# A change to a kernel

A Trainium2 kernel in raw Bass. Each change is traced through the code before it is run; then its result is given, and at the end why.

## The inputs

From the reference program:

~~~python
D_MODEL = 1024
BATCH = 1
SEQ = 1024
DEPTH = 1
BRANCH_WIDTH = D_MODEL // 2
HEAD_DIM = 64
N_BRANCH = 4
CONV_WIDTH_A = BRANCH_WIDTH
CONV_K = 3
NSA_HEADS = BRANCH_WIDTH // HEAD_DIM
NSA_KV_GROUPS = 2
NSA_REP = NSA_HEADS // NSA_KV_GROUPS
NSA_WIDTH = NSA_HEADS * HEAD_DIM
KV_WIDTH = NSA_KV_GROUPS * HEAD_DIM
CMP_BLOCK = 32
CMP_STRIDE = 16
SLC_BLOCK = 64
SLC_TOPN = 16
WIN = 512
Q_BLOCK = 128
NEG = -1e30
FORCE = 1e6
POOL_WINDOWS = (2, 4, 8, 16)
POOL_GROUPS = len(POOL_WINDOWS)
POOL_GROUP_DIM = BRANCH_WIDTH // POOL_GROUPS
POOL_WIDTH = BRANCH_WIDTH
SGU_CHUNK = 128
SGU_GROUPS = 4
SGU_WIDTH = BRANCH_WIDTH
SGU_GROUP_DIM = SGU_WIDTH // SGU_GROUPS
D_FF = 2816
FF_CONV_K = 3
RMS_EPS = 1e-6
IN_SPLITS = (CONV_WIDTH_A, CONV_WIDTH_A, CONV_WIDTH_A, NSA_WIDTH, 6 * KV_WIDTH, 3 * NSA_HEADS,
             POOL_WIDTH, 2 * SGU_WIDTH, N_BRANCH * D_MODEL)
N_IN = sum(IN_SPLITS)
kernel_name = 'hybrid_gated_parallel_mixer'
_drawn_inputs = setup_inputs
def setup_inputs(seed: int = 0) -> dict:
    key = jax.random.key(seed)
    k = jax.random.split(key, 20)
    f32 = jnp.float32
    nrm = lambda kk, shape: jax.random.normal(kk, shape, f32)
    L = DEPTH
    return {
        'x': nrm(k[0], (BATCH, SEQ, D_MODEL)),
        'norm1_g': 1.0 + 0.1 * nrm(k[1], (L, D_MODEL)),
        'w_in': nrm(k[2], (L, D_MODEL, N_IN)) * D_MODEL ** -0.5,
        'conv_a_w': nrm(k[3], (L, CONV_K, CONV_WIDTH_A)) * CONV_K ** -0.5,
        'qk_norm_g': 1.0 + 0.1 * nrm(k[4], (L, 4, HEAD_DIM)),
        'cmp_pe': 0.5 * nrm(k[5], (L, 2, CMP_BLOCK, HEAD_DIM)),
        'cmp_w1': nrm(k[6], (L, 2, CMP_BLOCK * HEAD_DIM, HEAD_DIM)) * (CMP_BLOCK * HEAD_DIM) ** -0.5,
        'cmp_w2': nrm(k[7], (L, 2, HEAD_DIM, HEAD_DIM)) * HEAD_DIM ** -0.5,
        'pool_w': nrm(k[8], (L, POOL_GROUPS, POOL_GROUP_DIM, POOL_GROUP_DIM)) * POOL_GROUP_DIM ** -0.5,
        'pool_scale': 1.0 + 0.1 * nrm(k[9], (L, POOL_WIDTH)),
        'sgu_norm_g': 1.0 + 0.1 * nrm(k[10], (L, SGU_WIDTH)),
        'sgu_w': nrm(k[11], (L, SGU_GROUPS, SGU_CHUNK, SGU_CHUNK)) * SGU_CHUNK ** -0.5,
        'sgu_b': 1.0 + 0.1 * nrm(k[12], (L, SGU_GROUPS, SGU_CHUNK)),
        'w_branch': nrm(k[13], (L, N_BRANCH, BRANCH_WIDTH, D_MODEL)) * BRANCH_WIDTH ** -0.5,
        'w_o': nrm(k[14], (L, D_MODEL, D_MODEL)) * D_MODEL ** -0.5,
        'norm2_g': 1.0 + 0.1 * nrm(k[15], (L, D_MODEL)),
        'w_up': nrm(k[16], (L, D_MODEL, 2 * D_FF)) * D_MODEL ** -0.5,
        'conv_ff_w': nrm(k[17], (L, FF_CONV_K, D_FF)) * FF_CONV_K ** -0.5,
        'w_down': nrm(k[18], (L, D_FF, D_MODEL)) * D_FF ** -0.5,
    }
def setup_inputs(seed=0):
    import zlib
    import numpy as np
    out = dict(_drawn_inputs(seed))
    spreads = {}
    factors = {'qk_norm_g': 8.0, 'sgu_norm_g': 2.76}
    for name, (base, spread) in spreads.items():
        noise = np.random.default_rng([zlib.crc32(name.encode()), seed]).standard_normal(out[name].shape)
        drawn = base * np.exp(spread * noise) if base else spread * noise
        out[name] = __import__('jax').numpy.asarray(drawn.astype(out[name].dtype))
    for name, factor in factors.items():
        out[name] = (out[name] * factor).astype(out[name].dtype)
    return out
~~~

## The kernel

This version passes the check below. Parts that the changes do not touch are left out, as marked.

~~~python
from contextlib import ExitStack
import numpy as np
import concourse.bass as bass
from concourse import mybir
ALU = mybir.AluOpType
ACT = mybir.ActivationFunctionType
F32 = mybir.dt.float32
I32 = mybir.dt.int32
F32R = mybir.dt.float32r
BF16 = mybir.dt.bfloat16
AX = mybir.AxisListType.X
P = 128
S = 1024
DM = 1024
BW = 512
HD = 64
GROUPS = 2
REP = 4
CMP_STRIDE = 16
CMP_BLOCK = 32
WIN = 512
# ... lines 22 to 26 left out
TT = S // P
KT = DM // P
# ... lines 29 to 32 left out
CW = NCMP + 1
# ... lines 34 to 63 left out
        self.eng, self.sem, self.n, self.base, self.at = eng, sem, 0, 0, 0
    def enter(self, i, per_turn):
        self.base, self.at, self.per_turn = i * per_turn, self.n, per_turn
# ... lines 67 to 81 left out
def after(eng, semaphore, base, n):
    if n > 0:
        eng.wait_ge(semaphore, base + n)
PAIRS = ([("gate", b, m) for b in (1, 0) for m in (0, 2, 4, 6)]
# ... lines 86 to 95 left out
    return sum(not plain(v) for v in range(u))
def pair_product(u):
    return sum(8 if plain(v) else 7 for v in range(u))
def pair_operand(u):
    return sum(4 if plain(v) else 7 for v in range(u))
PRODUCTS = [(u, j) for u in range(ALL) for j in range(8 if plain(u) else 7)]
OPERANDS = [(u, i) for u in range(ALL) for i in range(4 if plain(u) else 7)]
GATE_PRODUCTS, GATE_OPERANDS = pair_product(NPAIR), pair_operand(NPAIR)
# ... lines 104 to 106 left out
def operands_at(k):
    first, end = (4, GATE_OPERANDS) if k <= GATE_PRODUCTS else (GATE_OPERANDS + 4, len(OPERANDS))
# ... lines 109 to 114 left out
TILE_ORDER = [list(range(TT - 1, -1, -1)), list(range(TT))]
NTILES = GROUPS * TT
EARLY = 8
EARLY_TILE = NTILES - EARLY // 2
LAST = NTILES - 1
KEYS_0 = 3
HIGH_LAST, HEADS_LAST = 4, 6
COMPRESS_FILL = {7: (0,), 8: (1,), 9: (2,), 10: (3,)}
SILU_1, SECOND_1, VALUES_1, TURN_1, KEYS_1 = 11, 14, 14, 17, 17
def attention_tasks():
    tasks = []
    for g in range(GROUPS):
        for i in TILE_ORDER[g]:
            first = max(0, i - WIN // P)
            tasks.append((i, "slc", 0, (i + 1) * P, i + 1, g))
            tasks.append((i, "win", first * P, (i + 1 - first) * P, i + 1 - first, g))
            tasks.append((i, "cmp", 0, CW, 1, g))
    return tasks
def attention_pieces(keys):
    pieces = []
    for c in range(0, keys, HALF):
        w = min(HALF, keys - c)
        heads = min(REP, HALF // w)
        heads = REP if heads == REP else 2 if heads >= 2 else 1
        pieces += [(r, heads, c, w) for r in range(0, REP, heads)]
    return pieces
# ... lines 141 to 147 stand in the diff
    first_unit = [units.index((n, 0)) for n in range(len(tasks))]
    last_unit = [first_unit[n] + tasks[n][4] - 1 for n in range(len(tasks))]
# ... lines 150 to 165 stand in the diff
            if last + LAG + 1 == u:
                slot["turn"] = n
            if last + LAG + 2 == u and n % 3 == 2:
                slot["sum"] = n // 3
            if last + LAG + 3 == u and n % 3 == 2:
# ... lines 171 to 181 stand in the diff
        piece_end[n] = at + 1
    assert piece_end[0] == EARLY
    wide = [n for n, t in enumerate(tasks) if t[3] > HALF]
    both_at, BOTH = {n: k for k, n in enumerate(wide)}, len(wide)
    BRANCH = {"cmp": 0, "slc": 1, "win": 2}
    with ExitStack() as ctx:
        def place(name, at_kb, shape, dt):
            return nc.alloc_sbuf_tensor_at(name, shape, dt, offset=SBUF_BASE + int(at_kb * KB))
# ... lines 190 to 193 left out
        outg_h = [place(f"outg_h{g}", at, [P, 2, S], F32R) for g, at in enumerate((64, 162))]
        outg_l = [place(f"outg_l{g}", at, [P, 2, S], F32R) for g, at in enumerate((72, 170))]
# ... lines 196 to 200 left out
        raw = place("raw", 96, [P, 2, 1024], F32)
        kv_raw = [place(f"kv_raw{g}", at, [P, 4, 12 * HD], F32) for g, at in enumerate((190, 80))]
        wp_h = place("wp_h", 104, [P, KT, PW], F32R)
        wp_l = place("wp_l", 104 + KT * PW * 4 / KB, [P, KT, PW], F32R)
# ... lines 205 to 211 stand in the diff
        q_ring = [place(f"q_tile{t}", at, [P, REP, P], F32R) for t, at in enumerate(
            (SBUF_LOW + 8.125, SBUF_LOW + 10.125, 100, 102, 96, 98, 191.25, 193.25))]
        kAB = [place(f"kAB{g}", at, [P, 4, S], F32R) for g, at in enumerate((162, 80))]
        v_h = [place(f"v_h{g}", at, [P, 2, TT, HD + 1], F32R) for g, at in enumerate((178, SBUF_LOW))]
        v_l = [place(f"v_l{g}", at + 4.0625, [P, 2, TT, HD + 1], F32R) for g, at in enumerate((178, SBUF_LOW))]
# ... lines 217 to 220 left out
        qkn = place("qkn", 201.25, [P, 6, HD], F32)
        ones = place("ones", 186.25, [P, P], F32R)
        h1 = [place(f"h1{g}", at, [HD, 2, CW], F32) for g, at in enumerate((SBUF_LOW + 12.125, 197.5))]
# ... lines 224 to 314 left out
        ident = small("ident", [P, P])
# ... lines 316 to 340 left out
        bank = ctx.enter_context(nc.psum_tensor("bank", [P, 8, HALF], F32))
# ... lines 342 to 393 left out
        pcopy_done = sem("pcopy_done")
# ... lines 395 to 398 left out
        qkl_done = sem("qkl_done")
        qkT_done = sem("qkT_done")
        evq_done = sem("evq_done")
        evk_done = sem("evk_done")
        placed_done = sem("placed_done")
# ... lines 404 to 411 left out
        shift_done = sem("shift_done")
        s_done = sem("s_done")
        exp_done = sem("exp_done")
# ... lines 415 to 506 left out
        def q_tile(g, t):
            return q_ring[t][:, :, :] if g else qT[:, :, t * P:(t + 1) * P]
# ... lines 509 to 515 left out
        def unit_of_tile(g, t):
            return last_unit[3 * (g * TT + TILE_ORDER[g].index(t)) + 2]
# ... lines 518 to 579 left out
        def _(sp):
# ... lines 581 to 630 left out
            def pair_load(u):
                if u == NPAIR:
                    sp.wait_ge(pl_done, 2 + PIECE["ff"])
                elif u == NPAIR + 1:
# ... lines 635 to 641 stand in the diff
                    sp.wait_ge(pair_low, pair_operand(u - 2) + (4 if plain(u - 2) else 6))
                    if not plain(u - 2):
                        sp.wait_ge(pair_side, 4 * sevens(u - 2) + 4)
                kind, b, m = PAIRS[u]
                if kind == "gate":
                    columns = [COL_MERGE + b * DM + (m + a) * P for a in range(2)]
                elif kind == "taps":
                    columns = [(a + 1) * BW + m * P for a in range(2)]
                elif kind == "up":
# ... lines 651 to 653 left out
                source = w_up_k if kind == "up" else w_in_k
                for a, col in enumerate(columns):
                    sp.dma_start(pair_raw(u)[:, a, :].rearrange("p (k n) -> p k n", k=KT),
                                 source[:, :, col:col + P]).then_inc(pair_loaded[u % 2], 16)
            def pair_store(u):
                kind, b, m = PAIRS[u]
# ... lines 660 to 824 left out
            for step in range(SLOTS + 2, STEPS):
# ... lines 826 to 850 left out
                if step == 5 * MID + 8:
                    sp.wait_ge(post_done, 2 * sum(POSTS[:5]))
                    sp.dma_start(out_tiles[:, 0:4, :], x2[:, 0:4, :]).then_inc(out_done, 16)
            sp.wait_ge(post_done, 2 * sum(POSTS[:6]))
            sp.dma_start(out_tiles[:, 4:8, HALF:DM], x2[:, 4:8, HALF:DM]).then_inc(out_done, 16)
            for t in (4, 6):
                sp.wait_ge(post_done, 2 * sum(POSTS[:6]) + (t - 2) // 2)
# ... lines 858 to 860 left out
        def _(pool):
            nc.gpsimd.memset(ident[:, :], 0.0).then_inc(consts_made, 1)
# ... lines 863 to 880 left out
            nc.gpsimd.tensor_copy(identb[:, :], ident[:, :]).then_inc(consts_made, 1)
            def place_added(T):
# ... lines 883 to 887 left out
                nc.gpsimd.tensor_tensor(dup[:, T % 2, 8:10, :].rearrange("p j (h d) -> p j h d", h=2),
                                        raw_heads.unsqueeze(2).broadcast_to([P, 2, 2, HD]), pe_rows[:, :, :, :],
                                        ALU.add).then_inc(placed_done, 1)
            for m, c in enumerate(POOL_SPLITS):
                pool.wait_ge(wp_loaded[c], 16 * SPLIT_DMAS[c])
                nc.gpsimd.tensor_copy(wp_piece(wp_h, c), raw_piece(0, c)).then_inc(wph_pool, 1)
            for m, c in enumerate(POOL_SPLITS):
                pool.wait_ge(wph_pool, m + 1)
                nc.gpsimd.tensor_tensor(wp_piece(wp_l, c), raw_piece(0, c), wp_piece(wp_h, c).bitcast(F32),
                                        ALU.subtract).then_inc(wpl_pool, 1)
            for T in range(LAST):
                place_added(T)
            def make_shift(n):
# ... lines 901 to 917 stand in the diff
                    i = slot["sum"]
                    pool.wait_ge(gated, 3 * i + 3)
                    o = [o_gated[:, (3 * i + b) % 4, :] for b in range(3)]
                    nc.gpsimd.tensor_tensor(o[0], o[0], o[1], ALU.add).then_inc(pool_chain, 1)
                    pool.wait_ge(pool_chain, i + 1)
                    nc.gpsimd.tensor_tensor(o[0], o[0], o[2], ALU.add).then_inc(summed, 1)
            def pair_sides(u):
# ... lines 925 to 934 left out
                nc.gpsimd.tensor_tensor(side[1][:, :], r[2], r[3], ALU.add).then_inc(pair_side, 1)
# ... lines 936 to 991 left out
        def _(act):
# ... lines 993 to 1006 left out
            def high_x(t, half):
                act.wait_ge(xT_done if half else xT_first, t + 1)
                nc.scalar.activation(actT_h[:, 4 * half:4 * half + 4, t * P:(t + 1) * P], x_half(t, half),
                                     ACT.Copy).then_inc(xh_done if half else xh_first, 1)
            def high_weights(g, c):
# ... lines 1012 to 1014 left out
                nc.scalar.activation(wp_piece(wp_h, c), raw_piece(g, c), ACT.Copy).then_inc(wph_done, 1)
# ... lines 1016 to 1030 left out
            def evacuate_transposes(T):
                g, t = divmod(T, TT)
                act.wait_ge(qkT_done, T + 1)
                q_bank, _, c_bank, c_at = turned_heads(T)
# ... lines 1035 to 1042 left out
                nc.scalar.activation(kcT[HD:P, :, t * P + lo - CMP_STRIDE:(t + 1) * P - CMP_STRIDE],
                                     kc[HD:P, :, lo:P], ACT.Copy).then_inc(evq_done, 1)
# ... lines 1045 to 1056 left out
            def compressed_keys(g, step):
                act.wait_ge(compress_pe, step)
                nc.scalar.activation(kcAB[g][:, :, 0:NCMP], bank[:, compress_bank(g), 384:384 + 2 * CW].rearrange(
                    "p (a n) -> p a n", a=2)[:, :, 0:NCMP], ACT.Copy).then_inc(compress_act, 1)
            def projected(T):
# ... lines 1062 to 1065 left out
                nc.scalar.activation(proj[:, T % 2, QW:PW], bank[:, 2 * (T % 2) + 1, 0:PW - QW],
                                     ACT.Copy).then_inc(pcopy_done, 1)
# ... lines 1068 to 1070 left out
            def high_heads(T):
# ... lines 1072 to 1076 left out
                kd = d[:, 4:8, :].rearrange("p (t a) (u d) -> p t a u d", a=2, u=2)
# ... lines 1078 to 1081 left out
                nc.scalar.activation(v_h[g][:, :, t, 0:HD], pv[:, 3:6:2, :], ACT.Copy).then_inc(qkh_done, 1)
# ... lines 1083 to 1105 left out
            def pair_high_part(n):
                u, i = OPERANDS[n]
                act.wait_ge(pair_loaded[u % 2], 32 * (u // 2 + 1) + (LATE if u >= NPAIR else 0))
                if not plain(u) and i in (1, 2, 4, 6):
                    act.wait_ge(pair_side, 4 * sevens(u) + {1: 1, 2: 3, 4: 2, 6: 4}[i])
                if GATE_OPERANDS <= n < GATE_OPERANDS + 4:
                    act.wait_ge(mm_done, 2 + CHUNK["ff"])
# ... lines 1113 to 1122 stand in the diff
                if slot["n"] == KEYS_0 + 1:
                    compressed_keys(0, 3)
                if slot["n"] == HEADS_LAST:
                    evacuate_transposes(LAST)
                if slot["n"] == SILU_1:
                    compressed_sigmoid(1, 4)
                    act.wait_ge(glog_done, NTILES)
                    for g in range(GROUPS):
                        ins = nc.scalar.activation(glog[g][:, :, :], glog[g][:, :, :], ACT.Exp, scale=-1.0)
                    ins.then_inc(gate_done, 1)
                if slot["n"] == KEYS_1 + 1:
                    compressed_keys(1, 6)
                if UNITS - 4 <= slot["n"] < UNITS:
                    pair_high_part(slot["n"] - UNITS + 4)
# ... lines 1137 to 1148 stand in the diff
                    after(act, turned, 0, n - 1)
                    nc.scalar.activation(oT[:, n % 2, :], bank[0:HD + 1, 5 + n % 2, :], ACT.Copy).then_inc(evac_done, 1)
                if slot["final"] is not None:
                    i = slot["final"]
                    act.wait_ge(final_done, i + 1)
                    q0 = TILE_ORDER[i // TT][i % TT] * P
                    nc.scalar.activation(outg_h[i // TT][:, :, q0:q0 + P],
                                         bank[:, 2, 0:2 * P].rearrange("p (b n) -> p b n", b=2), ACT.Copy).then_inc(oh_done, 1)
# ... lines 1157 to 1181 left out
            def pair_seeded(u):
                act.wait_ge(pair_mm, pair_product(u) + 1)
                nc.scalar.activation(pair_bank(u, 1), pair_bank(u, 0), ACT.Copy).then_inc(pair_seed, 1)
            def pair_third(u):
# ... lines 1186 to 1191 left out
                nc.scalar.activation(pair_rest(u), pair_bank(u, 3), ACT.Copy).then_inc(pair_fe, 1)
            def high_difference(i, h, f, ready):
                for k in range(4):
                    act.wait_ge(diff_done, ready + k + 1)
                    if i == 3:
                        act.wait_ge(dl_done, 4 + k + 1)
                    nc.scalar.activation(h[:, k, :], f[:, k, :], ACT.Copy).then_inc(dh_done, 1)
            def high(m, slot, dst, src):
                act.wait_ge(piece_loaded[slot], (m // 2) * 16 + 16 if isinstance(m, int) else m)
                nc.scalar.activation(dst, src, ACT.Copy).then_inc(ph_done, 1)
            def high_ring(m, c):
                act.wait_ge(piece_loaded[m % 2], m // 2 * 16 + 16)
                act.wait_ge(mm_done, c + 1)
                nc.scalar.activation(ring_h[:, m % 2, :], raw[:, m % 2, :], ACT.Copy).then_inc(ph_done, 1)
            for k in range(7, GATE_PRODUCTS + 1):
# ... lines 1207 to 1239 left out
                elif PAIRS[u][0] == "taps" and j == 6:
# ... lines 1241 to 1246 left out
                    nc.scalar.activation(kept[2][:, :], pair_wide(u), ACT.Copy).then_inc(pair_act, 1)
                    act.wait_ge(pair_act, evacuations(u, 0) + 1)
                    act.sem_inc(taps_c, 1)
            def high_conv(q):
# ... lines 1251 to 1253 left out
                nc.scalar.activation(outa_h[:, q, :], conv_raw[q % 2][:, :], ACT.Copy).then_inc(obh_done, 1)
# ... lines 1255 to 1279 left out
            nc.scalar.activation(pool_wh[:, :, :], pool_w32[:, :, :], ACT.Copy).then_inc(poolw_h, 1)
# ... lines 1281 to 1284 left out
            for q in range(BK):
# ... lines 1286 to 1290 left out
                nc.scalar.activation(pool_p[:, q % 2, 16:], flat[:, (q % 2) * 1024:(q % 2 + 1) * 1024],
                        ACT.Copy).then_inc(poolp_done, 1)
# ... lines 1293 to 1297 left out
                nc.scalar.activation(pool_dh[:, :], pool_d[:, :], ACT.Copy).then_inc(pooldh_done, 1)
# ... lines 1299 to 1317 left out
            def gate_out(q):
                act.wait_ge(mix_done, q + 1)
                nc.scalar.activation(outb_h[:, q, :], sgu_u[:, q, :], ACT.Copy).then_inc(obh_done, 1)
            for q in range(BK):
                m, ck_ = PIECE["u"] + q, CHUNK["u"] + q
                high_ring(m + 1, ck_ + 1)
                if q == 1:
                    act.wait_ge(swT_done, 1)
                    nc.scalar.activation(sgu_wh[:, :, :], bank[:, 4, :].rearrange("p (g t) -> p g t", g=BK),
                            ACT.Copy).then_inc(swh_done, 1)
                for t in MIXED[q]:
# ... lines 1329 to 1331 left out
                    nc.scalar.activation(sgu_vh[:, t % 4, :], sgu_v[:, t, :], ACT.Copy).then_inc(vsh_done, 1)
# ... lines 1333 to 1341 left out
            for k in range(KT):
                act.wait_ge(acc_done, 2 + 3 * KT + k + 1)
                nc.scalar.activation(actT_h[:, k, :], merged[:, k, :], ACT.Copy).then_inc(mgh_done, 1)
# ... lines 1345 to 1358 left out
            def whole_tile(t):
# ... lines 1360 to 1364 left out
                nc.scalar.activation(t3_f[:, :, cols], turned_tile(4, t)[:, 4:8, :], ACT.Copy).then_inc(whole_done, 1)
# ... lines 1366 to 1376 left out
            def high_t(h, f, ready):
                for k in range(4):
                    act.wait_ge(diff_done, DIFFS + ready + k + 1)
                    nc.scalar.activation(h[:, k, :], f[:, k, :], ACT.Copy).then_inc(dh_done, 1)
            def step_highs(step):
# ... lines 1382 to 1387 left out
                nc.scalar.activation(left_h[:, step % SLOTS, :], left_raw[:, step % SLOTS, :], ACT.Copy).then_inc(step_high, 1)
# ... lines 1389 to 1393 left out
                nc.scalar.activation(right_h[:, step % SLOTS, :], block_of(RIGHT[m], p), ACT.Copy).then_inc(step_high, 1)
            for t in range(TT):
# ... lines 1396 to 1398 left out
                nc.scalar.activation(actT_h[:, :, t * P:(t + 1) * P], turned_tile(4, t), ACT.Copy).then_inc(xh_done, 1)
# ... lines 1400 to 1444 left out
        def _(dve):
# ... lines 1446 to 1470 left out
            def input_mean(t):
                dve.wait_ge(sq_done, t + 1)
                nc.vector.tensor_scalar(xa[:, t % 2, 0:1], ssq[:, t:t + 1], 1.0 / DM, EPS, ALU.mult,
                        ALU.add).then_inc(xa_done, 1)
# ... lines 1475 to 1510 left out
            def heads_squares(T):
                g, t = divmod(T, TT)
                dve.wait_ge(pcopy_done, T + 1)
# ... lines 1514 to 1522 left out
                nc.vector.tensor_scalar(qa[:, :], qt[:, :], 1.0 / HD, EPS, ALU.mult, ALU.add).then_inc(qa_done, 1)
# ... lines 1524 to 1530 left out
            def heads_normed(T):
# ... lines 1532 to 1534 left out
                nc.vector.tensor_tensor(qkn[:, 0:4, :], q, qy[:, 0:4].unsqueeze(2).broadcast_to([P, 4, HD]),
                        ALU.mult)
                ch.link(nc.vector.tensor_tensor(qkn[:, 4:6, :], k,
                        qy[:, 4:6].unsqueeze(2).broadcast_to([P, 2, HD]), ALU.mult))
                nc.vector.tensor_tensor(qkn[:, 0:4, :], qkn[:, 0:4, :],
                        gains[:, 0:1, :].broadcast_to([P, 4, HD]), ALU.mult)
                nc.vector.tensor_tensor(qkn[:, 4:6, :], qkn[:, 4:6, :], gains[:, 2:4, :],
                        ALU.mult).then_inc(qn_done, 1)
            def low_heads(T):
                g, t = divmod(T, TT)
                kv = proj[:, T % 2, QW:QW + 6 * HD].rearrange("p (t d) -> p t d", d=HD)
                dve.wait_ge(qkh_done, T + 1)
# ... lines 1547 to 1556 stand in the diff
                dve.wait_ge(rows_done, at + 1)
                after(dve, shift_done, 0, n - MAXIMA + 1)
                nc.vector.tensor_reduce(nmx[:, n % MAXIMA, c // HALF, r0:r0 + heads],
                                        bank[:, 7 if at < EARLY else at % 2, 0:heads * w].rearrange("p (r n) -> p r n", r=heads),
                                        AX, ALU.max, negate=True).then_inc(max_done, 1)
                if at + 1 == piece_end[n] and n in wide:
                    dve.wait_ge(max_done, at + 1)
                    nc.vector.tensor_tensor(nmx[:, n % MAXIMA, 0, :], nmx[:, n % MAXIMA, 0, :],
                                            nmx[:, n % MAXIMA, 1, :], ALU.min).then_inc(both_done, 1)
            def compressed_silu(g, rooted):
                dve.wait_ge(compress_act, rooted)
                h = h1[g][:, :, 0:NCMP]
                if g:
                    ch.link(nc.vector.tensor_scalar(h, h, 1.0, None, ALU.add))
# ... lines 1571 to 1612 left out
            def compressed_values(g, step):
# ... lines 1614 to 1621 left out
                nc.vector.tensor_scalar(xa[0:NCMP, 0, 0:1], xa[0:NCMP, 0, 3:4], 1.0 / HD, EPS, ALU.mult,
                        ALU.add).then_inc(compress_dve, 1)
# ... lines 1624 to 1642 left out
            dve.wait_ge(proj_done, NTILES)
            dve.wait_ge(placed_done, LAST)
# ... lines 1645 to 1649 left out
            def low_part(u, n, j):
                dve.wait_ge(pth_done, u + 1)
                nr = CW if tasks[n][1] == "cmp" else P
                nc.vector.tensor_tensor(pT_l[0:nr, u % RING, :], pT[0:nr, u % RING, :],
                                        pT_h[0:nr, u % RING, :].bitcast(F32), ALU.subtract).then_inc(ptl_done, 1)
# ... lines 1655 to 1659 left out
            for slot in slots:
# ... lines 1661 to 1683 left out
                if slot["turn"] is not None:
# ... lines 1685 to 1691 left out
                    i, kind, g = tasks[n][0], tasks[n][1], tasks[n][5]
# ... lines 1693 to 1713 left out
            def whole(out_, h, l, k):
                nc.vector.tensor_tensor(out_[:, k, :], h[:, k, :].bitcast(F32), l[:, k, :].bitcast(F32),
                                        ALU.add).then_inc(whole_done, 1)
# ... lines 1717 to 1736 left out
            def conv_tap(u, j):
# ... lines 1738 to 1748 left out
                else:
                    nc.vector.scalar_tensor_tensor(o_, taps_u[:, 2:S + 2], coef, o_, ALU.mult, ALU.add).then_inc(taps_done, 1)
# ... lines 1751 to 1767 left out
            def pair_uppers(u):
                dve.wait_ge(pair_mm, pair_product(u) + 3)
                dve.wait_ge(pair_fe, sevens(u) + 1)
                nc.vector.tensor_tensor(pair_bank(u, 2), pair_rest(u), pair_bank(u, 1), ALU.add).then_inc(pair_upper, 1)
            def pair_others(u):
                dve.wait_ge(pair_mm, pair_product(u) + 5)
                nc.vector.tensor_tensor(pair_rest(u), pair_rest(u), pair_bank(u, 1), ALU.add).then_inc(pair_other, 1)
# ... lines 1775 to 1823 left out
            def gated_branch(b, m, c, own_gate=False):
# ... lines 1825 to 1842 left out
                else:
                    nc.vector.tensor_tensor(merged[:, m, :], merged[:, m, :], sig[:, a, :], ALU.add).then_inc(acc_done, 1)
# ... lines 1845 to 1878 left out
            nc.vector.tensor_scalar(va[:, 0, :], va[:, 3, :], 1.0 / BW, EPS, ALU.mult, ALU.add).then_inc(va_done, 1)
# ... lines 1880 to 1894 left out
            for q, w in enumerate(POOL_WINDOWS):
# ... lines 1896 to 1900 left out
                cur_, shift, k = pool_p[:, q % 2, :], 1, 0
                while shift < w:
                    nxt = pool_s[:, k % 2, :]
                    ch.link(nc.vector.tensor_tensor(nxt[:, 16:], cur_[:, 16:], cur_[:, 16 - shift:S + 16 - shift], ALU.add))
                    cur_, shift, k = nxt, shift * 2, k + 1
# ... lines 1906 to 1946 left out
            for q in range(BK):
# ... lines 1948 to 1952 left out
                for t in (MIXED[q - 1] if q else ()):
                    dve.wait_ge(mix_mm, t + 1)
                    nc.vector.tensor_tensor(sgu_m[:, t, :, :], bank[:, 4 + t % 4, :].rearrange("p (g t) -> p g t", g=BK),
                                            sgu_bias[:, :, :], ALU.add).then_inc(mb_done, 1)
# ... lines 1957 to 1995 left out
            def residual(t):
# ... lines 1997 to 1999 left out
                nc.vector.tensor_tensor(x2[:, t, :], x2[:, t, :], flat[:, b * HALF:(b + 2) * HALF],
                        ALU.add).then_inc(x2_done, 1)
            def second_norm(t0, t1, count):
                dve.wait_ge(sq_done, TT + t1)
                nc.vector.tensor_scalar(x2a[:, 0, t0:t1], ssq[:, t0:t1], 1.0 / DM, EPS, ALU.mult,
                        ALU.add).then_inc(xa_done, 1)
                inverse_root(x2a[:, 0, t0:t1], x2a[:, 1, t0:t1], x2a[:, 2, t0:t1], x2a[:, 3, t0:t1], t1 - t0, xr_done,
                        TT + count)
            def other_taps(f, half):
# ... lines 2009 to 2011 left out
                for i, back in enumerate((1, 2)):
# ... lines 2013 to 2015 left out
                    nc.vector.scalar_tensor_tensor(tile_[:, lo:at + HALF], flat[:, b + lo - back:b + at + HALF - back],
                                                   tap(f, 2 - back), tile_[:, lo:at + HALF], ALU.mult,
                                                   ALU.add).then_inc(conv_done, 1)
# ... lines 2019 to 2130 left out
        def _(pe):
# ... lines 2132 to 2146 left out
            def transposes(T):
                pe.wait_ge(qkl_done, T + 1)
                pe.wait_ge(placed_done, T + 1)
# ... lines 2150 to 2179 left out
            def rows(at, n, r0, heads, c, w):
                i, kind, k0, keys, blocks, g = tasks[n]
# ... lines 2182 to 2184 left out
                else:
                    b = at % 2
                    after(pe, max_done, 0, max(at - 1, EARLY))
                    if at < EARLY + 2:
                        pe.wait_ge(pcopy_done, LAST)
# ... lines 2190 to 2204 left out
            for T in range(NTILES):
# ... lines 2206 to 2210 left out
                for k in range(KT):
# ... lines 2212 to 2221 left out
                    if t == 0 and k in (0, 2, 4):
                        ready = {0: 4, 2: 4, 4: 6} if g else {0: 3, 2: 4, 4: 5}
                        pe.wait_ge(wpl_done, g * (SPLITS - len(POOL_SPLITS)) + ready[k])
# ... lines 2225 to 2229 left out
                    first, last = k == 0, k == KT - 1
# ... lines 2231 to 2239 left out
                if T == 0:
                    pe.wait_ge(const_loaded, 16 * (3 + P // L16))
                    nc.tensor.transpose(bank[:, 6, 0:CHAN], chan_rows[:, :], ident[0:CHAN, 0:CHAN]).then_inc(chan_turned, 1)
                if 1 <= T < TT - 1:
                    turn_x(T + 1, 1)
                if T == TT + 1:
                    pe.wait_ge(evq_done, TT)
                    pe.wait_ge(xl_done, TT)
                    pe.wait_ge(w1_loaded, 16 * 4)
                    compress_first(0, (0, 1, 2, 3))
            pe.wait_ge(max_done, EARLY)
            compress_second(0)
# ... lines 2252 to 2260 stand in the diff
                else:
                    nr, at = P, k0 + j * P
                    kh, kl = (kAB[g][:, 2 * (kind == "win") + a, at:at + P] for a in range(2))
# ... lines 2264 to 2277 stand in the diff
                if j == 0:
                    after(pe, evac_done, 0, n - 1)
                if kind == "cmp":
                    nr, vh, vl = CW, vc_h[g][:, :], vc_l[g][:, :]
                else:
                    ty = 0 if kind == "slc" else 1
                    nr, vh, vl = P, v_h[g][:, ty, k0 // P + j, :], v_l[g][:, ty, k0 // P + j, :]
                o = bank[0:HD + 1, 5 + n % 2, :]
                nc.tensor.matmul(o, vh, pT_h[0:nr, u % RING, :], start=j == 0, stop=False)
                nc.tensor.matmul(o, vh, pT_l[0:nr, u % RING, :], start=False, stop=False)
                nc.tensor.matmul(o, vl, pT_h[0:nr, u % RING, :], start=False, stop=j == blocks - 1).then_inc(pv_done, 1)
# ... lines 2289 to 2296 left out
            def plain_product(k):
                u, j = PRODUCTS[k]
                half, i = divmod(j, 4)
# ... lines 2300 to 2303 left out
                if u == NPAIR and j == 2:
                    pe.wait_ge(x2_done, TT)
                if u == NPAIR + 1 and j == 0:
                    pe.wait_ge(whole_done, DIFFS + 4)
# ... lines 2308 to 2314 stand in the diff
                    pe.wait_ge(gated, NT)
                if u == 1 and j == 6:
                    pe.wait_ge(ol_done, NTILES)
                pe.wait_ge(pair_low, n + 1)
                row = ((b11, b21), (b12, b22))[half]
                pair_block_product(pair_bank(u, (half, half, 2 + half, 2 + half)[i]), n, row[i % 2], i % 2 == 0, i % 2 == 1)
            gate_blocks = [(h[:, :, :], l[:, :, :]) for h, l in ((d3_h, d3_l), (d2_h, d2_l), (d1_h, d1_l), (d4_h, d4_l))]
            def pair_step(k):
# ... lines 2323 to 2325 left out
                if j == 0 and f < 0:
                    after(pe, pair_act, 0, evacuations(u - 1, 0))
# ... lines 2328 to 2331 left out
                if j == 1 and not plain(u - 2):
                    after(pe, pair_fe, 0, sevens(u - 1))
# ... lines 2334 to 2340 left out
                    pe.wait_ge(dl_done, {1: 4, 2: 8, 4: 12, 5: 16}[j] + (DIFFS if f >= 0 else 0))
                pe.wait_ge(pair_low, n + 1)
                d3, d2, d1, d4 = (t3, t2, t1, t4) if f >= 0 else gate_blocks
                role = (0, 3, 1, 0, 1, 2, 1)[j]
# ... lines 2345 to 2353 stand in the diff
                if slot["n"] == LAG:
                    pe.wait_ge(evk_done, LAST)
                if slot["n"] == KEYS_0 + 2:
                    pe.wait_ge(compress_act, 3)
                if slot["n"] == HEADS_LAST:
                    transposes(LAST)
                if slot["n"] in COMPRESS_FILL:
                    pe.wait_ge(evq_done, NTILES)
                    compress_first(1, COMPRESS_FILL[slot["n"]])
                if slot["n"] == 10:
                    pe.wait_ge(evk_done, NTILES)
                if slot["n"] == SECOND_1:
                    pe.wait_ge(compress_dve, 4)
                    compress_second(1)
                if slot["n"] == TURN_1:
                    pe.wait_ge(compress_dve, 6)
# ... lines 2370 to 2381 stand in the diff
                    after(pe, gated, 0, n)
                    for r in range(REP):
                        ins = nc.tensor.transpose(bank[:, 7, r * (HD + 1):(r + 1) * (HD + 1)],
                                                  oT[:, n % 2, r * P:(r + 1) * P], ident[0:HD + 1, 0:HD + 1])
                    ins.then_inc(turned, 1)
                if slot["final"] is not None:
                    i = slot["final"]
# ... lines 2389 to 2391 left out
                    after(pe, ol_done, 0, i)
# ... lines 2393 to 2559 left out
            for step in range(STEPS):
# ... lines 2561 to 2566 left out
                if p == 0 and m >= 2:
                    pe.wait_ge(post_done, 2 * sum(POSTS[:m - 1]))
# ... lines 2569 to 2583 left out
def kernel(**inputs):
# ... lines 2585 to 2588 left out
    for name in _INS:
        a = np.ascontiguousarray(inputs[name])
        arrays[f"in_{name}"] = a
        args.append(nc.dram_tensor(f"in_{name}", a.shape, mybir.dt.from_np(a.dtype), kind="ExternalInput").ap())
    args.append(nc.dram_tensor("out_0", (1, S, DM), F32, kind="ExternalOutput").ap())
    build(nc, *args)
    return run(nc, [arrays], core_ids=[0]).results[0]["out_0"]
~~~

## The check

Each version is built for the chip and then run in the instruction-level simulator with its race detector on. The run must end, and the outputs must be finite and agree with the reference within bounds. A version can fail by a data race, a semaphore race, a deadlock, NaN or inf, wrong values, a read of memory that it has not written, or a refusal by the build. The simulator fills memory that was never written with NaN and refuses most reads of bytes that still belong to an earlier tile.

## Change 1, to the kernel above

~~~diff
--- before.py
+++ after.py
@@ -141,7 +141,9 @@
 LAG = 3
 LEAD = 12
 RING = 4
-MAXIMA = 4
+MAXIMA = 6
+SHIFTS = 3
+ROW_LEAD = 2
 def attention_slots(tasks):
     units = [(n, j) for n, t in enumerate(tasks) for j in range(t[4])]
     pieces = [(n,) + p for n, t in enumerate(tasks) for p in attention_pieces(t[3])]
@@ -150,16 +152,21 @@
     slots, at = [], EARLY
     early = [(p,) + pieces[p] for p in range(EARLY)]
     for u in range(len(units) + LAG + 4):
-        slot = dict(n=u, pieces=[], unit=None, values=None, turn=None, sum=None, final=None, evacuate=None)
+        slot = dict(n=u, pieces=[], unit=None, values=None, turn=None, sum=None, final=None, evacuate=None, row=None, heads=None, shifts=[])
         ahead = units[min(u, len(units) - 1)][0] + MAXIMA - 1
         while at < len(pieces) and pieces[at][0] <= ahead and (tasks[pieces[at][0]][1] != "cmp" or u > KEYS_0 + 2) and (
-                first_unit[pieces[at][0]] <= u + 3 or at <= u + LEAD and len(slot["pieces"]) < 2):
+                first_unit[pieces[at][0]] <= u + ROW_LEAD + 2 or at <= u + LEAD and len(slot["pieces"]) < 2):
             slot["pieces"].append((at,) + pieces[at])
             at += 1
         if u < len(units):
             slot["unit"] = (u,) + units[u]
         if LAG <= u < len(units) + LAG:
             slot["values"] = (u - LAG,) + units[u - LAG]
+        for n, first in enumerate(first_unit):
+            if tasks[n][1] != "cmp" and n and max(first - ROW_LEAD, 0) == u:
+                slot["row"] = n
+            if n % 3 == 0 and n and u == (HEADS_LAST + 2 if n == 3 else first_unit[n - 3]):
+                slot["heads"] = n // 3
         for n, last in enumerate(last_unit):
             if last + LAG == u:
                 slot["evacuate"] = n
@@ -171,11 +178,27 @@
                 slot["final"] = n // 3
         slots.append(slot)
     assert at == len(pieces)
-    return early, slots, last_unit, len(units), len(pieces)
+    unit_at, row_at, at = {}, {0: 0}, 1
+    ready = [0] * len(tasks)
+    for slot in slots:
+        for piece in slot["pieces"]:
+            ready[piece[1]] = slot["n"]
+    read = [first_unit[n] if t[1] == "cmp" else max(first_unit[n] - ROW_LEAD, 0) for n, t in enumerate(tasks)]
+    for n in range(1, len(tasks)):
+        ready[n] = max(ready[n], ready[n - 1], read[n - SHIFTS] if n >= SHIFTS else 0)
+        slots[ready[n]]["shifts"].append(n)
+    for slot in slots:
+        if slot["unit"]:
+            unit_at[slot["unit"][0]] = at
+            at += 1
+        if slot["row"] is not None:
+            row_at[slot["row"]] = at
+            at += 1
+    return early, slots, last_unit, len(units), len(pieces), unit_at, row_at, at
 def build(nc, x, norm1_g, w_in, conv_a_w, qk_norm_g, cmp_pe, cmp_w1, cmp_w2, pool_w, pool_scale,
           sgu_norm_g, sgu_w, sgu_b, w_branch, w_o, norm2_g, w_up, conv_ff_w, w_down, out):
     tasks = attention_tasks()
-    early, slots, last_unit, UNITS, PIECES = attention_slots(tasks)
+    early, slots, last_unit, UNITS, PIECES, unit_at, row_at, SCORES = attention_slots(tasks)
     NT = len(tasks)
     piece_end = [0] * NT
     for at, n, *_ in early + [piece for slot in slots for piece in slot["pieces"]]:
@@ -205,7 +228,8 @@
         pT = place("pT", 104, [P, RING, HALF], F32)
         pT_h = place("pT_h", 112, [P, RING, HALF], F32R)
         pT_l = place("pT_l", 120, [P, RING, HALF], F32R)
-        shift = place("shift", 128, [P, MAXIMA, REP, P], F32R)
+        shift = place("shift", 128, [P, SHIFTS, REP, P], F32R)
+        q_row = [place(f"q_row{i}", at, [P, REP, P], F32R) for i, at in enumerate((134, 189.125))]
         oT = place("oT", 136, [HD + 1, 2, HALF], F32)
         o_gated = place("o_gated", 140.5, [P, 4, REP * HD], F32)
         qT = place("qT", 146, [P, REP, S], F32R)
@@ -635,7 +659,7 @@
                     sp.wait_ge(xT_done, 2 * TT)
                 elif u < PLAIN:
                     if u == 0:
-                        sp.wait_ge(s_done, unit_of_tile(1, 5) + 1)
+                        sp.wait_ge(s_done, unit_at[unit_of_tile(1, 5)] + 1)
                     else:
                         sp.wait_ge(pv_done, last_unit[3 * TT - 1] + 1)
                 else:
@@ -901,17 +925,17 @@
                 pool.wait_ge(max_done, piece_end[n])
                 if tasks[n][3] > HALF:
                     pool.wait_ge(both_done, both_at[n] + 1)
-                if n >= MAXIMA:
-                    pool.wait_ge(s_done, last_unit[n - MAXIMA] + 1)
-                nc.gpsimd.tensor_tensor(shift[:, n % MAXIMA, :, :], ident[:, :].unsqueeze(1).broadcast_to([P, REP, P]),
+                if n >= SHIFTS:
+                    read = row_at[n - SHIFTS] if n % 3 < 2 else unit_at[last_unit[n - SHIFTS]]
+                    pool.wait_ge(s_done, read + 1)
+                nc.gpsimd.tensor_tensor(shift[:, n % SHIFTS, :, :], ident[:, :].unsqueeze(1).broadcast_to([P, REP, P]),
                                         nmx[:, n % MAXIMA, 0, :].unsqueeze(2).broadcast_to([P, REP, P]),
                                         ALU.mult).then_inc(shift_done, 1)
             pool.wait_ge(proj_done, NTILES)
             make_shift(0)
             for slot in slots:
-                for at, n, *_ in slot["pieces"]:
-                    if at + 1 == piece_end[n]:
-                        make_shift(n)
+                for n in slot["shifts"]:
+                    make_shift(n)
                 if slot["n"] == 2:
                     place_added(LAST)
                 if slot["sum"] is not None:
@@ -1113,10 +1137,28 @@
                 elif n >= 4:
                     act.wait_ge(pair_mm, last_product(n - 4) + 1)
                 nc.scalar.activation(operand_h(n), pair_source(n), ACT.Copy).then_inc(pair_high, 1)
+            def row_heads(i):
+                g, t = divmod(i, TT)
+                if i == 1:
+                    act.wait_ge(qkl_done, NTILES)
+                    act.wait_ge(placed_done, NTILES)
+                if i >= 2:
+                    act.wait_ge(s_done, unit_at[last_unit[3 * i - 5]] + 1)
+                else:
+                    nc.scalar.activation(q_row[i][96:P, :, :], ident[96:P, :].unsqueeze(1).broadcast_to([32, REP, P]), ACT.Copy)
+                nc.scalar.activation(q_row[i % 2][0:HD, :, :], q_tile(g, TILE_ORDER[g][t])[0:HD, :, :], ACT.Copy)
+            def shift_row(n):
+                at, p0 = row_at[n], HD + 32 * (n % 3)
+                act.wait_ge(s_done, at + 1)
+                nc.scalar.activation(q_row[n // 3 % 2][p0:p0 + 32, :, :],
+                                     bank[p0:p0 + 32, 3 + at % 2, :].rearrange("p (r n) -> p r n", r=REP),
+                                     ACT.Copy).then_inc(exp_done, 1)
             projected(LAST)
             evacuate_transposes(LAST - 1)
             compressed_root(2)
             heads_root(LAST)
+            row_heads(0)
+            shift_row(0)
             for slot in slots:
                 if slot["n"] == HIGH_LAST:
                     high_heads(LAST)
@@ -1137,12 +1179,17 @@
                 if slot["unit"]:
                     u, n, j = slot["unit"]
                     nr = CW if tasks[n][1] == "cmp" else P
-                    act.wait_ge(s_done, u + 1)
+                    at = unit_at[u]
+                    act.wait_ge(s_done, at + 1)
                     after(act, ptl_done, 0, u - RING + 1)
-                    nc.scalar.activation(pT[0:nr, u % RING, :], bank[0:nr, 3 + u % 2, :], ACT.Exp).then_inc(exp_done, 1)
-                    act.wait_ge(exp_done, u + 1)
+                    nc.scalar.activation(pT[0:nr, u % RING, :], bank[0:nr, 3 + at % 2, :], ACT.Exp).then_inc(exp_done, 1)
+                    act.wait_ge(exp_done, at + 1)
                     after(act, pv_done, 0, u - RING + 1)
                     nc.scalar.activation(pT_h[0:nr, u % RING, :], pT[0:nr, u % RING, :], ACT.Copy).then_inc(pth_done, 1)
+                if slot["heads"] is not None:
+                    row_heads(slot["heads"])
+                if slot["row"] is not None:
+                    shift_row(slot["row"])
                 if slot["evacuate"] is not None:
                     n = slot["evacuate"]
                     act.wait_ge(pv_done, last_unit[n] + 1)
@@ -1547,10 +1594,12 @@
                 d = dup[:, T % 2, :, :]
                 nc.vector.tensor_tensor(d[:, 0:REP, HD:P], qkn[:, 0:4, :], d[:, 0:REP, 0:HD], ALU.subtract)
                 kd = d[:, 4:8, :].rearrange("p (t a) (u d) -> p t a u d", a=2, u=2)
-                for ty in range(2):
-                    nc.vector.tensor_tensor(kd[:, ty, 1, :, :],
-                            qkn[:, 4 + ty, :].unsqueeze(1).broadcast_to([P, 2, HD]),
-                                            kd[:, ty, 0, :, :], ALU.subtract)
+                if T < 2:
+                    for ty in range(2):
+                        for branch in range(2):
+                            nc.vector.tensor_scalar(kd[:, ty, 1, 1, branch * 32:(branch + 1) * 32], ident[:, 0:32], 0.0,
+                                                    1 / 32 if ty == branch else 0.0, ALU.mult, ALU.add)
+                nc.vector.tensor_tensor(kd[:, :, 1, 0, :], qkn[:, 4:6, :], kd[:, :, 0, 0, :], ALU.subtract)
                 nc.vector.tensor_tensor(v_l[g][:, :, t, 0:HD], kv[:, 3:6:2, :], v_h[g][:, :, t, 0:HD].bitcast(F32),
                                         ALU.subtract).then_inc(qkl_done, 1)
             def row_maximum(at, n, r0, heads, c, w):
@@ -2252,9 +2301,12 @@
             transposes(LAST - 1)
             def scores(u, n, j):
                 i, kind, k0, keys, blocks, g = tasks[n]
-                if j == 0:
+                at = unit_at[u]
+                if j == 0 and kind == "cmp":
                     pe.wait_ge(shift_done, n + 1)
-                after(pe, exp_done, 0, u - 1)
+                elif j == 0:
+                    pe.wait_ge(exp_done, row_at[n] + 1)
+                after(pe, exp_done, 0, at - 1)
                 q = q_tile(g, i)
                 if kind == "cmp":
                     nr, kh, kl, mask = CW, kcAB[g][:, 0, :], kcAB[g][:, 1, :], cmask[:, i, :]
@@ -2264,14 +2316,23 @@
                     mask = tri[:, :] if j == blocks - 1 else None
                     if kind == "win" and i >= WIN // P and j == 0:
                         mask = wstart[:, :]
-                o = bank[0:nr, 3 + u % 2, :]
+                o = bank[0:nr, 3 + at % 2, :]
                 nc.tensor.matmul(o, kh, q, start=True, stop=False)
-                nc.tensor.matmul(o, kl, q, start=False, stop=False)
                 if mask is not None:
                     nc.tensor.matmul(o, mask, identb[:, :].unsqueeze(1).broadcast_to([P, REP, P]), start=False,
                             stop=False)
-                nc.tensor.matmul(o, ones[:, 0:nr], shift[:, n % MAXIMA, :, :], start=False,
-                        stop=True).then_inc(s_done, 1)
+                if kind == "cmp":
+                    nc.tensor.matmul(o, kl, q, start=False, stop=False)
+                    nc.tensor.matmul(o, ones[:, 0:nr], shift[:, n % SHIFTS, :, :], start=False,
+                                     stop=True).then_inc(s_done, 1)
+                else:
+                    nc.tensor.matmul(o, kl, q_row[n // 3 % 2][:, :, :], start=False, stop=True).then_inc(s_done, 1)
+            def row_product(n):
+                at = row_at[n]
+                pe.wait_ge(shift_done, n + 1)
+                after(pe, exp_done, 0, at - 1)
+                nc.tensor.matmul(bank[:, 3 + at % 2, :], ones[:, :], shift[:, n % SHIFTS, :, :], start=True,
+                                 stop=True).then_inc(s_done, 1)
             def values(u, n, j):
                 i, kind, k0, keys, blocks, g = tasks[n]
                 pe.wait_ge(ptl_done, u + 1)
@@ -2308,7 +2369,7 @@
                 if u == 0 and j == 0:
                     pe.wait_ge(max_done, PIECES)
                 if u == 0 and j == 2:
-                    pe.wait_ge(exp_done, UNITS)
+                    pe.wait_ge(exp_done, SCORES)
                 if u == 1 and j == 0:
                     pe.wait_ge(evac_done, NT)
                 if u == 1 and j == 2:
@@ -2345,9 +2406,10 @@
                 pair_block_product(pair_bank(u, role), n, (b11, d3, d2, b21, d1, d4, b22)[j], j < 2, j != 0 or True,
                                    seeded=j >= 2)
             pe.wait_ge(compress_dve, 2)
+            pe.wait_ge(pcopy_done, NTILES)
+            pe.wait_ge(evq_done, LAST)
+            row_product(0)
             for slot in slots:
-                if slot["n"] == 1:
-                    pe.wait_ge(evq_done, LAST)
                 if slot["n"] == KEYS_0:
                     pe.wait_ge(compress_dve, 3)
                     compress_turn(0)
@@ -2370,12 +2432,12 @@
                     compress_turn(1)
                 for piece in slot["pieces"]:
                     rows(*piece)
-                if slot["n"] == 0:
-                    pe.wait_ge(pcopy_done, NTILES)
                 if slot["unit"]:
                     scores(*slot["unit"])
                 if slot["values"]:
                     values(*slot["values"])
+                if slot["row"] is not None:
+                    row_product(slot["row"])
                 if slot["turn"] is not None:
                     n = slot["turn"]
                     pe.wait_ge(evac_done, n + 1)
~~~

### Trace

**Step 1. The hunks in order.**
- Constants: `MAXIMA` 4→6, `SHIFTS = 3`, `ROW_LEAD = 2`.
- `attention_slots`: adds slot fields `row`, `heads` and `shifts`, plus the numberings `unit_at`, `row_at` and `SCORES`.
- `build`: unpacks the extra results.
- Placement: `shift` gets 3 slots; `q_row[0]` sits at 134 and `q_row[1]` at 189.125.
- SP: one `s_done` wait is renumbered.
- Pool: `make_shift` uses `SHIFTS` slots and is issued from `slot["shifts"]`.
- ACT: adds `row_heads` and `shift_row`. Exp reads `bank[.., 3 + at % 2]` with `at = unit_at[u]`, and `exp_done` also counts row copies.
- DVE: the lower-key tile's second half becomes 1/32 selectors, written for T < 2.
- PE: `scores` numbers by `at = unit_at[u]`, the slc/win shift moves into the `kl` product through `q_row`, and `row_product` is new.
- PE tail: the `exp_done` target becomes `SCORES`, and the `pcopy_done` and `evq_done` waits move ahead of `row_product(0)`.

**Step 2. Space.** `shift` takes 3·4·128·4 = 6144 bytes, 128 to 134. `q_row[0]` takes 2048 bytes, 134 to 136, and ends where `oT` starts. `q_row[1]` spans 189.125 to 191.125, just below `q_ring` at 191.25. It overlaps `kv_raw[0]` at 190, which stages group 0's weights. The first write to `q_row[1]` is in slot 8, after all projections. The lines that place buffers 217 to 220 are partly left out, so a neighbour below 189.125 cannot be seen.

**Step 3. Does the arithmetic hold?** For slc, selector columns 0..31 of the second half are 1/32, which land on partitions 64..95. For win they are columns 32..63, landing on 96..127. `shift_row` uses `p0 = HD + 32 * (n % 3)`: 64 for slc and 96 for win. Thirty-two equal rows times 1/32 give the shift, exactly scaled. Only k_low·q_low is dropped, which is tiny. The intended values are right.

**Step 4. Numbering.** `row_at[0] = 0`. Task 0 (slc, i = 7) has 8 units at slots 0..7, so `unit_at[0] = 1`, `unit_at[1] = 2`, up to `unit_at[6] = 7`. Task 1 starts at unit 8, so its row is in slot 6: `row_at[1] = 8` and `unit_at[7] = 9`. PE issues the score and then the row product in a slot; ACT issues exp, then heads, then row. Both orders match the numbers.

**Step 5. Which bank does `scores` write?** The function now opens with `at = unit_at[u]` and later writes `o = bank[0:nr, 3 + at % 2, :]`. Between them stands the unchanged branch:
`nr, at = P, k0 + j * P`
This rebinds `at` for every slc and win unit. Does the key offset ever have the right parity? `k0` is 0 or `first * P` and `j * P` is a multiple of 128, so `at` is always even and the bank is always 3. The wait `after(pe, exp_done, 0, at - 1)` is issued before the rebinding, so it keeps the intended number. Before the change the bank was `3 + u % 2`, which did not use this name. Only cmp units keep `unit_at`.

**Step 6. First trips with real numbers.**
- `row_product(0)`: at 0, bank 3. `shift_row(0)` waits for `s_done` 1, reads bank 3 and makes `exp_done` 1.
- Unit 0: number 1. PE waits for `exp_done` 1 and writes bank 3; `s_done` becomes 2. ACT exp waits for `s_done` 2 and reads bank 3 + 1 = 4, which this score did not write. It gets older contents. Who wrote bank 4 last is in left-out lines. `exp_done` becomes 2.
- Unit 1: number 2. PE waits for `exp_done` 1 and writes bank 3; `s_done` becomes 3. ACT waits for `s_done` 3 and reads bank 3; `exp_done` becomes 3 on its completion.
- Unit 2: number 3. PE waits only for `exp_done` 2 and writes bank 3 with `start=True`. Exp of unit 1 reads bank 3 and is counted only by `exp_done` 3.

Does anything else order that pair? Between the two scores PE issues a `rows` piece, which waits on `max_done`. The slot-1 `evq_done` wait is gone. Values begin at slot 3. None of these follows the exp of unit 1. A PE write and an ACT read of one bank on the same partitions are therefore unordered, which the Trainium skill's PSUM page describes as a bank collision that the hardware neither arbitrates nor stalls.

**Step 7. Middle and last trips.** The pattern repeats: an even-numbered unit's exp reads bank 3 while the next slc/win score may overwrite it, and an odd-numbered unit's exp reads bank 4. Row products with odd `row_at` write bank 4 properly. In group 1 the same holds for every slc/win unit, so wrong values would also result.

**Step 8. Is `q_row` itself ordered?** The `kl` product reads all 128 partitions of `q_row[n // 3 % 2]`. `shift_row(1)` in slot 6 writes partitions 96..127 of `q_row[0]`, waiting for `s_done` 9. Unit 7, the last slc unit, has number 9 and waits for `exp_done` 8, while `shift_row(1)` raises it to 9. So unit 7 may read those partitions during the write. The zero selector hides the value, yet the accesses are unordered. This is a second race, met later. Reuse between tiles is sound: `row_heads(i)` waits for the win task of tile i − 2.

**Step 9. Shift slots.** `make_shift(n)` for n ≥ 3 waits for `row_at[n-3]` or the cmp unit's number. Reader completion is covered. Each shift is scheduled no earlier than the slot of its slot's old reader, and PE meets that reader in or before that slot. No cycle appears: shift 1 only needs its pieces, and row 1 comes in slot 6.

**Step 10. Remaining operands.** In `kd`, the single subtraction has shape [P, 2, 64] on both sides. `ident[:, 0:32]` times 0 is finite. The copy at partition 96 spans 32 rows. No illegal operand appears.

**Step 11. Weighing.** The rebinding of `at` is met first. Unit 0's exp reads the wrong bank, giving stale values if bank 4 was written, or a never-written read otherwise. Two units later the PE write to bank 3 is unordered with the exp read, whatever the data. The `q_row` race follows at unit 7. With the race detector on, a data race is the forecast; wrong values or a bad read of bank 4 are the alternatives.

Verdict before the run: it fails with a data race (chance of passing: 3 in 100).

### Result

The version failed with a data race.

~~~text
PsumBankConflict: PSUM bank conflict (core 0): PE WRITE(bank) and the earlier Activation READ(bank) both use PSUM bank 3, partitions 0-31, and nothing orders them: the earlier instruction is Activation instruction #208 and engine PE is only synchronized with Activation instructions through #206.
Prior Instruction I-2474 : ACT Activation wait:S[s_done]>=3 out=[dt.float32@pT_65_set+512:[[2048, 128], [1, 512]]] in=[dt.float32@bank_set+1536:[[4096, 128], [1, 512]], 0, 1, 0] func=ActivationFunctionType.Exp  update:S[exp_done]++1
Current Instruction I-11462 :  PE Matmult wait:S[exp_done]>=2 out=[dt.float32@bank_set+1536:[[4096, 128], [1, 512]]] in=[dt.float32r@qT_73_set+896:[[4096, 128], [1024, 4], [1, 128]], dt.float32r@kAB0_82_set+256:[[4096, 128], [1, 128]]] start_tensor_calc=True stop_tensor_calc=False tile_size=(128, 128) tile_position=(0, 0) 
~~~

## Trying a fix

Steps 5 and 6 name it: the exp read of unit 1 (Activation #208, wait 3) and the unit 2 Matmult (wait 2, key offset 256) meet in bank 3. The key offset needs its own name. Step 8's `q_row` race is mended too, by a wait for the win row.

~~~diff
--- before.py
+++ after.py
@@ -2307,4 +2307,6 @@
                 elif j == 0:
                     pe.wait_ge(exp_done, row_at[n] + 1)
+                if kind == "slc" and j == blocks - 1:
+                    pe.wait_ge(exp_done, row_at[n + 1] + 1)
                 after(pe, exp_done, 0, at - 1)
                 q = q_tile(g, i)
@@ -2312,6 +2314,6 @@
                     nr, kh, kl, mask = CW, kcAB[g][:, 0, :], kcAB[g][:, 1, :], cmask[:, i, :]
                 else:
-                    nr, at = P, k0 + j * P
-                    kh, kl = (kAB[g][:, 2 * (kind == "win") + a, at:at + P] for a in range(2))
+                    nr, key = P, k0 + j * P
+                    kh, kl = (kAB[g][:, 2 * (kind == "win") + a, key:key + P] for a in range(2))
                     mask = tri[:, :] if j == blocks - 1 else None
                     if kind == "win" and i >= WIN // P and j == 0:
~~~

With `at` kept, scores and reads alternate over banks 3 and 4 in one numbering. The last slc unit follows its win row's product in issue order, even where `blocks` is 1, so the added wait for `row_at[n + 1] + 1` can be met: unit 7 waits for 9. The risk left is a hidden fault in unprinted neighbours, such as the space below 189.125 or another user of banks 3 and 4. Chance of passing: 77 in 100.

The patched version passed the check.

The run confirms that the two hunks together pass, though not on a chip; neither was tested alone, so the need for the `row_at[n + 1] + 1` wait rests on the code. The rename cures the bank fault. The wait orders the `q_row` pair, and gives up the overlap of each tile's last slc score with the copy of its win row. Keeping slc `kl` products off partitions 96 to 127 is another possible mend.

## Why change 1 failed

The rule that decides the case is that two engines on one PSUM bank and quadrant must be ordered; it comes from the message and the Trainium skill's page on PSUM. Before the change the bank came from `3 + u % 2`, which the rebinding did not touch, so writes and waits alternated together.

A chip would be harmed where the two accesses overlap in time (that page says colliding readers mostly get wrong data with an error raised), and also where the score of unit 2 overwrites bank 3 before the exp of unit 1 reads it. Odd-numbered slc and win units also read bank 4, which their scores never wrote, on any timing (not run).

The trace in hindsight. The real cause was reached. Step 5 decided it by finding the rebinding, and step 6 gave the very pair. The result settles that the checker stops at this conflict and not at the exp of unit 0 on bank 4, which step 6 left open because bank 4's earlier writer is in left-out lines. Step 2 left a neighbour below 189.125 open for the same reason; the patched version keeps that placement and passes. Step 8's `q_row` race is sound by the code, but no run reported it: unit 7 waited for a count of 8 while `shift_row(1)` makes 9.

To carry over. When a change makes a bank choice depend on a local name, follow that name through every branch down to its use. A later tuple assignment can rebind it after the wait has already used the intended value.
